# Reordering the engine streams at the entry of the up-projection: whole tiles, pieces, centres, taps and weight splits of pairs 0 and 1

A Trainium2 kernel in raw Bass, reviewed for correctness before it was run.

## The reference

~~~python
import jax, jax.numpy as jnp
from jax import lax
import numpy as np
D_MODEL = 1024
BATCH = 1
SEQ = 512
DEPTH = 1
DEC_BATCH = 1
DEC_SEQ = 512
PAST_LEN = 128
MIX_WIDTH = D_MODEL
MLA_WIDTH = MIX_WIDTH // 2
POOL_WIDTH = MIX_WIDTH - MLA_WIDTH
N_HEADS = 8
QK_NOPE_DIM = 64
QK_ROPE_DIM = 32
QK_HEAD_DIM = QK_NOPE_DIM + QK_ROPE_DIM
V_HEAD_DIM = MLA_WIDTH // N_HEADS
Q_LORA_RANK = D_MODEL // 4
KV_LORA_RANK = D_MODEL // 8
ROPE_THETA = 10000.0
Q_BLOCK = 128
POOL_WINDOWS = (2, 4, 8, 16)
N_POOL_GROUPS = len(POOL_WINDOWS)
POOL_GROUP_DIM = POOL_WIDTH // N_POOL_GROUPS
IN_WIDTH = Q_LORA_RANK + KV_LORA_RANK + QK_ROPE_DIM + POOL_WIDTH
D_FF = 2816
CONV_WIDTH = 3
PLE_DIM = 256
EPS = 1e-6
kernel_name = 'hybrid_mla_pool_encoder'
def _rmsnorm(x, g):
    xf = x.astype(jnp.float32)
    y = xf * lax.rsqrt(jnp.mean(xf * xf, axis=-1, keepdims=True) + EPS)
    return (y * g.astype(jnp.float32)).astype(x.dtype)
def _rope_tables(seq_len, dim, dtype):
    inv = 1.0 / (ROPE_THETA ** (np.arange(0, dim, 2, dtype=np.float32) / dim))
    ang = np.arange(seq_len, dtype=np.float32)[:, None] * inv[None, :]
    emb = np.concatenate([ang, ang], axis=-1)
    return jnp.asarray(np.cos(emb), dtype), jnp.asarray(np.sin(emb), dtype)
def _rope(x, cos, sin):
    half = x.shape[-1] // 2
    rot = jnp.concatenate([-x[..., half:], x[..., :half]], axis=-1)
    return x * cos + rot * sin
def _attend(q_nope, q_rope, k_nope, k_rope, v):
    B, S, H, dn = q_nope.shape
    nb = S // Q_BLOCK
    scale = QK_HEAD_DIM ** -0.5
    def block(args):
        qn, qr = args
        s = jnp.einsum('bqhd,bkhd->bhqk', qn, k_nope) + jnp.einsum('bqhd,bkd->bhqk', qr, k_rope)
        pr = jax.nn.softmax(s.astype(jnp.float32) * scale, axis=-1).astype(v.dtype)
        return jnp.einsum('bhqk,bkhd->bqhd', pr, v)
    qn_b = q_nope.reshape(B, nb, Q_BLOCK, H, dn).transpose(1, 0, 2, 3, 4)
    qr_b = q_rope.reshape(B, nb, Q_BLOCK, H, QK_ROPE_DIM).transpose(1, 0, 2, 3, 4)
    out = lax.map(block, (qn_b, qr_b))
    return out.transpose(1, 0, 2, 3, 4).reshape(B, S, H * V_HEAD_DIM)
def _multiscale_pool(u, pool_w, pool_scale):
    B, S, C = u.shape
    uf = u.astype(jnp.float32)
    cs = jnp.concatenate([jnp.zeros((B, 1, C), jnp.float32), jnp.cumsum(uf, axis=1)], axis=1)
    t = np.arange(S)
    means = []
    for g, w in enumerate(POOL_WINDOWS):
        lo = np.clip(t - w // 2, 0, S)
        hi = np.clip(t - w // 2 + w, 0, S)
        c = cs[:, :, g * POOL_GROUP_DIM:(g + 1) * POOL_GROUP_DIM]
        cnt = jnp.asarray((hi - lo).astype(np.float32))[None, :, None]
        means.append((c[:, hi] - c[:, lo]) / cnt)
    pooled = jnp.stack(means, axis=2)
    diff = (pooled - uf.reshape(B, S, N_POOL_GROUPS, POOL_GROUP_DIM)).astype(u.dtype)
    mixed = jnp.einsum('bsgc,gcd->bsgd', diff, pool_w).reshape(B, S, C)
    return mixed * pool_scale
def _dwconv3(h, conv_w, conv_b):
    hp = jnp.pad(h, ((0, 0), (1, 1), (0, 0)))
    return hp[:, :-2] * conv_w[0] + h * conv_w[1] + hp[:, 2:] * conv_w[2] + conv_b
def _layer(x, p, norm1, w_in, q_a_norm, w_q_b, kv_a_norm, w_kv_b, pool_w, pool_scale, w_out,
           norm2, w_up, conv_w, conv_b, w_down, norm3, w_ple_gate, b_ple_gate, w_ple_proj):
    B, S, _ = x.shape
    h = _rmsnorm(x, norm1) @ w_in
    o1 = Q_LORA_RANK
    o2 = o1 + KV_LORA_RANK
    o3 = o2 + QK_ROPE_DIM
    c_q, c_kv, k_rope, u = h[..., :o1], h[..., o1:o2], h[..., o2:o3], h[..., o3:]
    q = jnp.einsum('bsr,rhd->bshd', _rmsnorm(c_q, q_a_norm), w_q_b)
    kv = jnp.einsum('bsr,rhd->bshd', _rmsnorm(c_kv, kv_a_norm), w_kv_b)
    q_nope, q_rope = q[..., :QK_NOPE_DIM], q[..., QK_NOPE_DIM:]
    k_nope, v = kv[..., :QK_NOPE_DIM], kv[..., QK_NOPE_DIM:]
    cos, sin = _rope_tables(S, QK_ROPE_DIM, x.dtype)
    q_rope = _rope(q_rope, cos[:, None, :], sin[:, None, :])
    k_rope = _rope(k_rope, cos, sin)
    attn = _attend(q_nope, q_rope, k_nope, k_rope, v)
    pool = _multiscale_pool(u, pool_w, pool_scale)
    x = x + jnp.concatenate([attn, pool], axis=-1) @ w_out
    up = _dwconv3(_rmsnorm(x, norm2) @ w_up, conv_w, conv_b)
    gate, val = up[..., :D_FF], up[..., D_FF:]
    x = x + (jax.nn.silu(gate) * val) @ w_down
    g = jax.nn.sigmoid(_rmsnorm(x, norm3) @ w_ple_gate + b_ple_gate)
    x = x + (p @ w_ple_proj) * g
    return x
def _trunk(x, p, norm1, w_in, q_a_norm, w_q_b, kv_a_norm, w_kv_b, pool_w, pool_scale, w_out,
           norm2, w_up, conv_w, conv_b, w_down, norm3, w_ple_gate, b_ple_gate, w_ple_proj, final_norm):
    for i in range(DEPTH):
        x = _layer(x, p[i], norm1[i], w_in[i], q_a_norm[i], w_q_b[i], kv_a_norm[i], w_kv_b[i],
                   pool_w[i], pool_scale[i], w_out[i], norm2[i], w_up[i], conv_w[i], conv_b[i],
                   w_down[i], norm3[i], w_ple_gate[i], b_ple_gate[i], w_ple_proj[i])
    return _rmsnorm(x, final_norm)
def setup_inputs(seed: int = 0) -> dict:
    key = jax.random.key(seed)
    ks = jax.random.split(key, 24)
    f32 = jnp.float32
    def nrm(k, shape, fan_in):
        return jax.random.normal(k, shape, f32) * (fan_in ** -0.5)
    def gain(k, shape):
        return 1.0 + 0.05 * jax.random.normal(k, shape, f32)
    L = DEPTH
    return {
        'x_prompt': jax.random.normal(ks[0], (BATCH, SEQ, D_MODEL), f32),
        'x_sample': jax.random.normal(ks[1], (DEC_BATCH, DEC_SEQ, D_MODEL), f32),
        'p_prompt': jax.random.normal(ks[2], (DEPTH, BATCH, SEQ, PLE_DIM), f32),
        'p_sample': jax.random.normal(ks[3], (DEPTH, DEC_BATCH, DEC_SEQ, PLE_DIM), f32),
        'norm1': gain(ks[4], (L, D_MODEL)),
        'w_in': nrm(ks[5], (L, D_MODEL, IN_WIDTH), D_MODEL),
        'q_a_norm': gain(ks[6], (L, Q_LORA_RANK)),
        'w_q_b': nrm(ks[7], (L, Q_LORA_RANK, N_HEADS, QK_HEAD_DIM), Q_LORA_RANK),
        'kv_a_norm': gain(ks[8], (L, KV_LORA_RANK)),
        'w_kv_b': nrm(ks[9], (L, KV_LORA_RANK, N_HEADS, QK_NOPE_DIM + V_HEAD_DIM), KV_LORA_RANK),
        'pool_w': nrm(ks[10], (L, N_POOL_GROUPS, POOL_GROUP_DIM, POOL_GROUP_DIM), POOL_GROUP_DIM),
        'pool_scale': gain(ks[11], (L, POOL_WIDTH)),
        'w_out': nrm(ks[12], (L, MIX_WIDTH, D_MODEL), MIX_WIDTH),
        'norm2': gain(ks[13], (L, D_MODEL)),
        'w_up': nrm(ks[14], (L, D_MODEL, 2 * D_FF), D_MODEL),
        'conv_w': nrm(ks[15], (L, CONV_WIDTH, 2 * D_FF), CONV_WIDTH),
        'conv_b': 0.02 * jax.random.normal(ks[16], (L, 2 * D_FF), f32),
        'w_down': nrm(ks[17], (L, D_FF, D_MODEL), D_FF),
        'norm3': gain(ks[18], (L, D_MODEL)),
        'w_ple_gate': nrm(ks[19], (L, D_MODEL, D_MODEL), D_MODEL),
        'b_ple_gate': 0.02 * jax.random.normal(ks[20], (L, D_MODEL), f32),
        'w_ple_proj': nrm(ks[21], (L, PLE_DIM, D_MODEL), PLE_DIM),
        'final_norm': gain(ks[22], (D_MODEL,)),
    }
def reference(x_prompt, x_sample, p_prompt, p_sample, norm1, w_in, q_a_norm, w_q_b, kv_a_norm, w_kv_b,
              pool_w, pool_scale, w_out, norm2, w_up, conv_w, conv_b, w_down, norm3, w_ple_gate,
              b_ple_gate, w_ple_proj, final_norm):
    y_prompt = _trunk(x_prompt, p_prompt, norm1, w_in, q_a_norm, w_q_b, kv_a_norm, w_kv_b, pool_w,
                      pool_scale, w_out, norm2, w_up, conv_w, conv_b, w_down, norm3, w_ple_gate,
                      b_ple_gate, w_ple_proj, final_norm)
    y_sample = _trunk(x_sample, p_sample, norm1, w_in, q_a_norm, w_q_b, kv_a_norm, w_kv_b, pool_w,
                      pool_scale, w_out, norm2, w_up, conv_w, conv_b, w_down, norm3, w_ple_gate,
                      b_ple_gate, w_ple_proj, final_norm)
    return (y_prompt, y_sample)
_drawn_inputs = setup_inputs
def setup_inputs(seed=0):
    import zlib
    import numpy as np
    out = dict(_drawn_inputs(seed))
    spreads = {}
    factors = {'q_a_norm': 8.0,
     'kv_a_norm': 8.0,
     'conv_b': 18.047,
     'norm3': 200.0,
     'b_ple_gate': 200.0,
     'pool_scale': 8.0,
     'norm2': 6.879,
     'p_prompt': 2.794,
     'p_sample': 2.796,
     'w_ple_gate': 3.976,
     'w_ple_proj': 2.785}
    for name, (base, spread) in spreads.items():
        noise = np.random.default_rng([zlib.crc32(name.encode()), seed]).standard_normal(out[name].shape)
        drawn = base * np.exp(spread * noise) if base else spread * noise
        out[name] = __import__('jax').numpy.asarray(drawn.astype(out[name].dtype))
    for name, factor in factors.items():
        out[name] = (out[name] * factor).astype(out[name].dtype)
    return out
~~~

## The kernel before

This version passed the check below.

Parts that the change does not touch are left out, as marked.

~~~python
from contextlib import ExitStack
import numpy as np
import concourse.bass as bass
from concourse import mybir
F32 = mybir.dt.float32
F32R = mybir.dt.float32r
ACT = mybir.ActivationFunctionType
ALU = mybir.AluOpType
AX_X = mybir.AxisListType.X
P = 128
D = 1024
S = 512
NSEQ = 2
KT = D // P
TT = S // P
Q_RANK, KV_RANK, ROPE, NOPE, V_DIM, HEADS = 256, 128, 32, 64, 64, 8
HEAD = NOPE + ROPE
POOL_WINDOWS = (2, 4, 8, 16)
PAD = 8
UB = S + 2 * PAD
FF = 2816
FT = FF // P
NPAIR = FT // 2
EPS = 1e-6
LINE = 16
N1 = 4 * 2 * FT
N2, N3, GQ = N1 + KT, N1 + 2 * KT, N1 + 3 * KT
GKV, PSC, BG = GQ + 2, GQ + 3, GQ + 7
NF = BG + KT
NPAR = NF + KT
T_IN, T_POOL, T_ATT, T_OUT = 0, 6, 9, 17
POOL_TILE = {3: 2, 2: 3, 1: 4, 0: 7}
MIX_BANK = (6, 7, 4, 5, 6, 7, 6, 7)
T_UP = T_OUT + NSEQ * KT
T_DN = T_UP
NU = 7 * NPAIR
T_GATE = T_DN + NU
DN_G = (0, None, 2, None, None, 1, None)
DN_S = (None, 1, None, 2, 0, None, 3)
DN_W = ((0, 0), None, (1, 0), None, None, None, (1, 1))
DN_T = (None, 3, None, 1, 0, 2, None)
DN_FRESH = (0, 1, 4)
DN_ADD = ((1, 4), (1, 0), (0, 4), (0, 4), (0, 0), (1, 4))
# ... lines 44 to 47 left out
ACT_TURNED = (1, 3, 5, 7, 9)
ACT_SQUARES = 5
BANK = {"1": 0, "2": 0, "6": 1, "7": 1, "4": 1, "5": 2, "3": 2}
FRESH = ("1", "6", "5")
STEADY = ("1", "6", "5", "2", "7", "3", "4")
UP_SLOT = {"1": 0, "6": 1, "5": 2, "2": 3, "7": 0, "3": 1, "4": 2}
UP_COUNT = {"2": 1, "1": 2, "6": 3, "5": 4, "7": 5, "3": 6, "4": 7}
ENTRY = ("1", "5", "6", "2", "7", "3", "4")
PIECE = {"1": 0, "2": 4, "b": 8, "3": 12, "5": 16, "6": 20, "7": 24, "4": 28}
WHOLE_DONE = (1, 2, 4, 8)
def encoder(nc, x, p_in, w, y, consts):
    with ExitStack() as ctx:
        def sb(name, shape, dt=F32):
            return ctx.enter_context(nc.sbuf_tensor(name, shape, dt))
        def sem(name):
            return ctx.enter_context(nc.semaphore(name))
        par = sb("par", [P, LINE * -(-NPAR // LINE)])
        XT = sb("XT", [P, NSEQ * KT * S])
        XH = sb("XH", [P, NSEQ, KT, S], F32R)
        XL = sb("XL", [P, NSEQ, KT, S], F32R)
        XS = (1, 0)
        xt = XT[:, :].rearrange("p (s k t) -> p s k t", s=NSEQ, k=KT)
        R = sb("R", [P, NSEQ, S])
        ident = sb("ident", [P, P])
        ones = sb("ones", [P, P])
        WR = sb("WR", [P, 2, KT, P])
        WH = sb("WH", [P, 2, KT, P], F32R)
        WL = sb("WL", [P, 2, KT, P], F32R)
        diag = sb("diag", [P, TT, P])
        edge = sb("edge", [P, 4, 2 * PAD])
        V_COL, R_COL, SSX, NB, FS, FV, FR, HALF, CP = 0, 40, 80, 88, 100, 116, 124, 132, 140
        RS, RC = FS, FV
        col = sb("col", [P, LINE * -(-(CP + 32) // LINE)])
        SF = sb("SF", [P, LINE * -(-5124 // LINE)])
        with ExitStack() as tail:
            TL = tail.enter_context(nc.sbuf_tensor("TL", [P, 14 * D], F32))
        GHL = sb("GHL", [P, 2, 2, NSEQ, S], F32R)
        WDHL = sb("WDHL", [P, 2, 2, D], F32R)
        CHL = sb("CHL", [P, 2, 3, NSEQ, S], F32R)
        RB = sb("RB", [P, S])
        ones_r = sb("ones_r", [P, P], F32R)
        RH = sb("RH", [P, LINE], F32R)
        xtok = [v.rearrange("p (a d) -> p a d", a=TT) for v in (SF[:, 0:TT * D], TL[:, 0:TT * D])]
        prow = XT[:, 4096 - 512:4096].rearrange("p (a d) -> p a d", a=4)
        SQ = SF[:, 0:1024].rearrange("p (s t) -> p s t", s=NSEQ)
        SQT = SF[:, 1024:1536]
# ... lines 94 to 97 left out
        PD = XT[:, 0:4096].rearrange("p (s g t) -> p s g t", s=NSEQ, g=4)
        cs = XT[:, 4096:7168].rearrange("p (c s t) -> p c s t", c=3, s=NSEQ)
        PT = XT[:, :].rearrange("p (a k q) -> p a k q", a=4, k=TT)
        PB = [SF[:, 0:512], SF[:, 512:1024], SF[:, 4608:5120]]
        VB = [v.rearrange("p (k d) -> p k d", d=P) for v in (SF[:, 3072:4096], SF[:, 1536:2560])]
        QF = R
        QTMP = SQT
        DR = [SF[:, 2560:3072], diag[:, :, :].rearrange("p t q -> p (t q)")]
        QH, QL = GHL[:, 0], GHL[:, 1]
        KH = WDHL[:, 0].rearrange("p s (h t) -> p s h t", h=2)
        KL = WDHL[:, 1].rearrange("p s (h t) -> p s h t", h=2)
        AR = TL[:, 12 * D:14 * D].rearrange("p (a t) -> p a t", a=4)
        M1C = TL[:, 4 * D:6 * D].rearrange("p (a t) -> p a t", a=4)
        SB = XT[:, 0:4 * S].rearrange("p (a t) -> p a t", a=4)
        TB = XT[:, 4 * S:8 * S].rearrange("p (a t) -> p a t", a=4)
        SG = SF[:, 0:2048].rearrange("p (f s t) -> p f s t", f=2, s=NSEQ)
        CV = SF[:, 2048:3072].rearrange("p (s t) -> p s t", s=NSEQ)
        M5C = SF[:, 3072:4096].rearrange("p (f t) -> p f t", f=2)
        E1 = SF[:, 4096:5120].rearrange("p (f t) -> p f t", f=2)
        RAW = [WR, TL[:, 12 * D:14 * D].rearrange("p (a k m) -> p a k m", a=2, k=KT)]
        def quarter(f, r):
            return RAW[f][:, r // 2, 4 * (r % 2):4 * (r % 2) + 4, :]
        def s1_buf(f):
            return (RB[:, :], R[:, 1, :])[f].rearrange("p (k m) -> p k m", k=4)
        S2 = R[:, 0, :].rearrange("p (k m) -> p k m", k=4)
# ... lines 123 to 137 left out
        MOVE = {"1": (XH[:, 0, 0:4], XL[:, 0, 0:4]), "2": (XH[:, 0, 4:8], XL[:, 0, 4:8]),
# ... lines 139 to 141 left out
        RAWE = TL[:, 0:2 * D].rearrange("p (a k m) -> p a k m", a=2, k=KT)
        EWH, EWL = (WDHL[:, a].rearrange("p v (k m) -> p v k m", k=KT) for a in range(2))
        PTS = TL[:, 10 * D:12 * D].rearrange("p (a t) -> p a t", a=4)
        PTR = SF[:, 2048:4096].rearrange("p (a t) -> p a t", a=4)
        GH, GL = flat_g[:, 0], flat_g[:, 1]
        sq3 = [SF[:, 2052:2564], SF[:, 2564:3076]]
        ptok = TL[:, 8 * D:10 * D].rearrange("p (s t d) -> p s t d", s=NSEQ, t=TT)
        PLR = SF[:, 3076:3588].rearrange("p (a k m) -> p a k m", a=2, k=2)
        GZ = SF[:, 3588:4612].rearrange("p (a t) -> p a t", a=2)
        GS = [SF[:, 4612:5124], SF[:, 1540:2052]]
        PLH = WDHL[:, 0].rearrange("p k (a m) -> p a k m", m=P)
        PLL = WDHL[:, 1].rearrange("p k (a m) -> p a k m", m=P)
        PH, PL = (CHL[:, :, :, :, :].rearrange("p a c s t -> p (a c s t)")[:, b * D:(b + 2) * D].rearrange("p (k s t) -> p k s t", k=2, s=NSEQ)
                  for b in (0, 2))
        gain_row = TL[:, 0:D]
        OT = TL[:, D:4 * D].rearrange("p (a d) -> p a d", a=3)
        OUT1 = XT[:, XS[0] * KT * S:(XS[0] + 1) * KT * S].rearrange("p (a d) -> p a d", a=TT)
        ps = [ctx.enter_context(nc.psum_tensor(f"ps{b}", [P, 512], F32)) for b in range(8)]
        xt_dram = nc.dram_tensor("xt_scratch", (P, NSEQ * KT * S), F32, kind="Internal").ap()
        pt_dram = nc.dram_tensor("pt_scratch", (P, 4 * S), F32, kind="Internal").ap()
        g_dram = nc.dram_tensor("g_scratch", (P, 3 * NPAIR * S), F32, kind="Internal").ap().rearrange("p (j c) -> p j c", j=3)
        s_dram = nc.dram_tensor("s_scratch", (P, NPAIR * 4 * S), F32, kind="Internal").ap()
        t_dram = nc.dram_tensor("t_scratch", (P, NPAIR * 4 * S), F32, kind="Internal").ap()
# ... lines 165 to 312 left out
        def _(sp):
# ... lines 314 to 403 left out
            store_x2(3, 1, 7, 8)
            sp.wait_ge(uw_lo, 7)
            sp.wait_ge(w_lo, T_UP)
            for r in (1, 0, 2, 3):
# ... lines 408 to 425 left out
            for r, count in ((0, 10), (2, 12), (1, 13), (3, 14)):
                sp.wait_ge(uw_lo, count)
                load_raw(1, 1, r)
            sp.wait_ge(b_lo, 32)
# ... lines 430 to 436 left out
            def up_block(i, f, more=True, first=False):
                base = 7 * f
                if more:
                    sp.wait_ge(uw_lo, i * 14 + (base + UP_COUNT["7"]))
                    load_raw(i + 1, f, 0)
                    load_raw(i + 1, f, 2)
                    sp.wait_ge(uw_lo, i * 14 + (base + UP_COUNT["3"]))
                    load_raw(i + 1, f, 1)
                if f:
# ... lines 446 to 448 left out
                if more:
                    sp.wait_ge(uw_lo, i * 14 + (base + UP_COUNT["4"]))
                    load_raw(i + 1, f, 3)
                if f:
# ... lines 453 to 480 left out
            up_block(last, 0, more=False)
            sp.wait_ge(uw_lo, last * 14 + 7)
            for n in range(4):
                load_down(n)
            sp.wait_ge(uw_lo, last * 14 + 14)
            sp.wait_ge(g_out[0], 16 * last)
            for n in range(4):
# ... lines 488 to 549 left out
        def _(pe):
# ... lines 551 to 805 left out
            def out_tile(s, i, c, fresh=False, first=False):
# ... lines 807 to 811 left out
                for e, k in enumerate([4, 5, 6, 7, 0, 1, 2, 3]):
# ... lines 813 to 817 left out
                    if s and m == 2 and e == 3:
                        spread(B_X2, 4)
                    ins = mm3(pe, ps[c][:, :], WH[:, slot(n), k, :], WL[:, slot(n), k, :],
                              XH[:, s, k, :], XL[:, s, k, :], e == 0, e == KT - 1)
# ... lines 822 to 846 left out
            def product(kind, f, k_slot, ks=range(4), fresh=False):
                hi, lo = MOVE[kind]
                wh, wl = up_w(WH, k_slot), up_w(WL, k_slot)
                for k in ks:
# ... lines 851 to 854 left out
                if ks[-1] == 3:
                    ins.then_inc(m_done, 1)
            def whole(c, ks=range(KT)):
                s, val = divmod(c, 2)
                pe.wait_ge(uw_lo, 7 if val else 3)
                pe.wait_ge(x2_ready, KT + c + 5)
                for k in ks:
                    pe.wait_ge(b_lo, KT * s + k + 1)
                    hi, lo = (XH[:, s, k, :], XL[:, s, k, :]) if s == 0 or k >= 4 else (v[:, k, :] for v in MOVE["b"])
                    ins = mm3(pe, ps[c][:, :], EWH[:, val, k, :], EWL[:, val, k, :], hi, lo, k == 0, k == KT - 1)
                if ks[-1] == KT - 1:
                    ins.then_inc(m_done, 4 if c == 3 else 1)
            def entry(kind):
                idx = ENTRY.index(kind)
                pe.wait_ge(uw_lo, 8 + idx)
                if kind == "2":
                    pe.wait_ge(m_copied, copy_at(0, 0, 1, False))
# ... lines 872 to 876 left out
            def up(i, f):
                base, before = 7 * f, 4 * f - 8
                for kind in STEADY:
                    pe.wait_ge(uw_lo, i * 14 + (base + UP_COUNT[kind]))
                    if kind == "1":
                        pe.wait_ge(conv_done, i * 8 + (before + 1))
# ... lines 883 to 893 left out
            def down(n):
# ... lines 895 to 904 left out
                        else:
                            pe.wait_ge(dn_free, 4 * (p - 3) + m + 1)
                    ins = mm3(pe, ps[4 * (p % 2) + m][:, :], wh[:, m, :], wl[:, m, :], GH[:, n % 4, :], GL[:, n % 4, :],
                              k == 0 and p in DN_FRESH, k == NPAIR - 1, skip=True)
                    if k == NPAIR - 1:
                        ins.then_inc(dn_ready, 1)
                if k < NPAIR - 1:
                    ins.then_inc(dn_tile, 1)
            whole(0, range(0, 2))
            pe.wait_ge(sq_sum, 2 * KT - 1)
            pe.wait_ge(x_sq, ACT_SQUARES + 1)
            for t in range(TT):
                pe.matmul(ps[6][:, TT + t:TT + t + 1], SQ[:, 1, t * P:(t + 1) * P], ones[:, 0:1], start=True, stop=False)
                ins = pe.matmul(ps[6][:, TT + t:TT + t + 1], SQT[:, t * P:(t + 1) * P], ones[:, 0:1], start=False, stop=True)
            ins.then_inc(ss_ready, 1)
            whole(0, range(2, KT))
            spread(B_X2 + 1, 5)
            whole(1)
            entry("1")
            whole(2)
            whole(3)
            for kind in ENTRY[1:]:
                entry(kind)
            with pe.Fori(1, NPAIR) as i:
                up(i, 0)
                up(i, 1)
            for n in range(NU - 3):
                down(n)
            pe.wait_ge(sq_sum, 15 + 12)
            sums(6, 0).then_inc(ss_ready, 1)
            for n in range(NU - 3, NU):
                down(n)
            def gate(k):
# ... lines 938 to 1025 left out
        def _(act):
# ... lines 1027 to 1261 left out
            def ring_hi(n, more, free, count):
                act.wait_ge(ring_in[slot(n)], more * 8 + 16 * ((n - T_OUT) // 2 + 1))
                split_w_hi(act, n, free, count)
            def piece_hi(out, raw, free, count):
                act.wait_ge(free, count)
                act.activation(out, raw, ACT.Copy).then_inc(b_hi, 1)
# ... lines 1268 to 1277 left out
            for m in range(KT - 2):
# ... lines 1279 to 1283 left out
                if m >= 2:
                    for k in range(2 * m - 4, 2 * m - 2):
                        piece_hi(XH[:, 0, k, :], xt[:, XS[0], k, :], t_ready, k + 1)
            up_hi(quarter(1, 0), raw_in[1][0], 32, wo_ready, 2 * KT - 1, 0)
            up_hi(s1_buf(1), ws_ready, 2, wo_ready, 2 * KT - 1, 1)
            up_hi(S2, ws_ready, 6, wo_ready, 2 * KT, 2)
            act.wait_ge(x2_ready, 2 * KT)
# ... lines 1291 to 1293 left out
            def copy_m1(i, f, steady=True):
                act.wait_ge(m_done, done_at("1", i, f, steady))
                if steady:
                    act.wait_ge(m_summed, i * 6 + (3 * f - 3))
                act.activation(E1[:, f, :], ps[4 * f][:, :], ACT.Copy).then_inc(m_copied, 1 if steady else 2)
            def copy_m5(i, f, steady=True):
                act.wait_ge(m_done, done_at("5", i, f, steady))
                if steady:
                    act.wait_ge(m_summed, i * 6 + (3 * f - 3))
# ... lines 1303 to 1305 left out
            def centre(out, bank, val, f):
                act.activation(out, ps[4 * f + bank][:, :], ACT.Identity, scale=taps_of(1, val, f), bias=taps_of(3, val, f)).then_inc(tap1, 1)
            def gate0(i, f, steady=True, copied=False):
                act.wait_ge(cp_ready, i + 1)
                act.wait_ge(m_done, done_at("2", i, f, steady))
                if steady:
                    act.wait_ge(g_out[f], i * 16)
# ... lines 1313 to 1321 left out
            def gate1(i, f, steady=True):
                act.wait_ge(m_done, done_at("3", i, f, steady))
                centre(SG[:, f, 1, :], 2, 0, f)
            def val0(i, f, steady=True):
                act.wait_ge(m_done, done_at("4", i, f, steady))
                act.wait_ge(g_ready, i * 4 + 2 * f)
                centre(CV[:, 0, :], 1, 1, f)
            def silu(i, f, s):
                act.wait_ge(conv_done, i * 8 + (4 * f + 2 * s + 1))
                act.activation(SG[:, f, s, :], SG[:, f, s, :], ACT.Silu).then_inc(silu_done, 1)
            def whole_centre(c):
                out = (SG[:, 0, 0, :], CV[:, 1, :], SG[:, 0, 1, :], CV[:, 0, :])[c]
                bank, val = (0, 3, 2, 1)[c], c % 2
                act.wait_ge(m_done, WHOLE_DONE[bank])
                centre(out, bank, val, 0)
            for k in range(KT):
                piece_hi((MOVE["b"][0][:, k, :] if k < 4 else XH[:, 1, k, :]), xt[:, XS[1], k, :], t_ready, KT + k + 1)
            for k in range(4):
                piece_hi(XH[:, 1, k, :], xt[:, XS[0], k, :], t_ready, 2 * KT + k + 1)
            copy_m1(0, 1, False)
            up_hi(quarter(1, 2), ws_ready, 4, m_done, entry_at("1"), 0)
            for k in range(4):
                piece_hi(MOVE["6"][0][:, k, :], xt[:, XS[0], k, :], t_ready, 2 * KT + 4 + k + 1)
            act.wait_ge(cp_ready, 1)
            whole_centre(0)
            copy_m5(0, 1, False)
            up_hi(s1_buf(0), ws_ready, 8, m_done, entry_at("5"), 1)
            for k in range(4):
                piece_hi(MOVE["7"][0][:, k, :], xt[:, XS[1], k, :], tp_ready, k + 1)
            up_hi(quarter(1, 3), raw_in[1][1], 32, m_done, entry_at("6"), 2)
            whole_centre(1)
            for k in range(4):
                piece_hi(MOVE["4"][0][:, k, :], xt[:, XS[0], 4 + k, :], t4_ready, k + 1)
            up_hi(quarter(0, 1), raw_in[0][1], 64, m_done, entry_at("2"), 3)
            up_hi(quarter(0, 0), raw_in[0][0], 64, m_done, entry_at("7"), 0)
            for c in range(2, 4):
                whole_centre(c)
            up_hi(S2, ws_ready, 10, m_done, entry_at("3"), 1)
            silu(0, 0, 0)
            silu(0, 0, 1)
            gate0(0, 1, False)
            up_hi(s1_buf(0), ws_ready, 9, m_done, entry_at("4"), 2)
            val1(0, 1, False)
            gate1(0, 1, False)
            silu(0, 1, 0)
            val0(0, 1, False)
            copy_m1(1, 0)
            silu(0, 1, 1)
            def up_block(i, f, more=True, copied=False):
                n, raws = i + f, 4 * (1 - f)
                if not copied:
                    copy_m1(i, f)
                up_hi(quarter(f, 2), ws_ready, i * 8 + (4 * f + 3), m_done, i * 14 + up_at("1", f), UP_SLOT["7"])
                up_hi(quarter(f, 1), ws_ready, i * 8 + (4 * f + 4), m_done, i * 14 + up_at("6", f), UP_SLOT["3"])
                copy_m5(i, f)
                up_hi(quarter(f, 3), raw_in[f][1], i * 32 + 32, m_done, i * 14 + up_at("5", f), UP_SLOT["4"])
                gate0(i, f, copied=copied)
                if more:
                    up_hi(quarter(1 - f, 1), raw_in[1 - f][1], n * 32 + 32, m_done, i * 14 + up_at("2", f), UP_SLOT["2"])
                    up_hi(quarter(1 - f, 0), raw_in[1 - f][0], n * 32 + 32, m_done, i * 14 + up_at("7", f), UP_SLOT["1"])
                val1(i, f)
                gate1(i, f)
                if more:
                    up_hi(S2, ws_ready, i * 8 + (4 * f + 6), m_done, i * 14 + up_at("3", f), UP_SLOT["6"])
                silu(i, f, 0)
                val0(i, f)
                if more:
                    up_hi(s1_buf(1 - f), ws_ready, i * 8 + (4 * f + 5), m_done, i * 14 + up_at("4", f), UP_SLOT["5"])
                silu(i, f, 1)
            up_block(1, 0, copied=True)
            up_block(1, 1)
# ... lines 1393 to 1397 left out
            def down_w(n):
                act.wait_ge(wd_in[n % 4], 16 * (n // 4 + 2))
                if n < 4:
                    act.wait_ge(m_done, last * 14 + up_at("2734"[n], 1))
                else:
                    act.wait_ge(*unit_done(n - 4))
                act.activation(up_w(WH, d_slot(n)), up_w(WR, d_slot(n)), ACT.Copy).then_inc(w_hi, 1)
            def down_g(n):
                act.wait_ge(g_in[n % 4], 16 * (n // 4 + 2))
                if n < 4:
                    act.wait_ge(m_done, last * 14 + up_at("6", 1))
                else:
                    act.wait_ge(*unit_done(n - 4))
                act.activation(GH[:, n % 4, :], AR[:, n % 4, :], ACT.Copy).then_inc(g_hi, 1)
            copy_m1(last, 1)
            up_hi(quarter(1, 2), ws_ready, last * 8 + 7, m_done, last * 14 + up_at("1", 1), UP_SLOT["7"])
            up_hi(quarter(1, 1), ws_ready, last * 8 + 8, m_done, last * 14 + up_at("6", 1), UP_SLOT["3"])
            copy_m5(last, 1)
            up_hi(quarter(1, 3), raw_in[1][1], last * 32 + 32, m_done, last * 14 + up_at("5", 1), UP_SLOT["4"])
            gate0(last, 1)
            down_w(0)
            down_g(0)
# ... lines 1420 to 1424 left out
            down_g(2)
            silu(last, 1, 0)
            val0(last, 1)
            down_w(3)
            down_g(3)
            silu(last, 1, 1)
            def m1_copy(m):
                act.wait_ge(dn_ready, m + 1)
# ... lines 1433 to 1520 left out
        def _(dve):
# ... lines 1522 to 1556 left out
            def mean(out, total, n, done=None):
                dve.tensor_scalar(out, total, 1.0 / n, EPS, ALU.mult, ALU.add).then_inc(done, 1)
            def diagonal(q, cols):
                dve.wait_ge(col_ready, cols)
                if q:
# ... lines 1562 to 1819 left out
            def norm_x2(s, m):
                dve.wait_ge(rb_ready, B_X2 + s + 1)
                piece = s * (1 + m // 4 + m // 7)
                dve.wait_ge(x2_out[piece], 16 if piece > 1 else 32)
                dve.scalar_tensor_tensor(xt[:, XS[s], m, :], xt[:, XS[s], m, :], par[:, N2 + m:N2 + m + 1], ps[4 + s][:, :],
                                         ALU.mult, ALU.mult).then_inc(t_ready, 1)
            def piece_lo(kind, k, raw):
                dve.wait_ge(b_hi, PIECE[kind] + k + 1)
                hi, lo = MOVE[kind]
                dve.tensor_tensor(lo[:, k, :], raw, f32(hi[:, k, :]), ALU.subtract).then_inc(b_lo, 1)
            def up_lo(raw, k_slot, count):
                dve.wait_ge(uw_hi, count)
                dve.tensor_tensor(up_w(WL, k_slot), raw, f32(up_w(WH, k_slot)), ALU.subtract).then_inc(uw_lo, 1)
            def norm2(s):
                dve.wait_ge(ss_ready, 4 + s)
# ... lines 1835 to 1842 left out
            for m in range(KT):
# ... lines 1844 to 1846 left out
                if m == 0:
                    norm2(0)
                    diagonal(B_X2, 5)
                if m < 2:
                    dve.wait_ge(uw_hi, 3 + 4 * m)
                    dve.tensor_tensor(EWL[:, m], RAWE[:, m], f32(EWH[:, m]), ALU.subtract).then_inc(uw_lo, 3 + m)
                if 2 <= m < 6:
                    for k in range(2 * m - 4, 2 * m - 2):
                        norm_x2(0, k)
                    for k in range(2 * m - 4, 2 * m - 2):
                        piece_lo("12"[k // 4], k % 4, xt[:, XS[0], k, :])
                if m == 6:
                    up_lo(quarter(1, 0), 0, 8)
                    up_lo(s1_buf(1), 1, 9)
            up_lo(S2, 2, 10)
            norm2(1)
            up_lo(quarter(1, 1), 3, 11)
            diagonal(B_X2 + 1, 6)
            def low_x2(m):
                if m == 0:
                    dve.wait_ge(pt_out, 16)
                piece_lo("b3"[m // 4], m % 4, xt[:, XS[1], m, :])
            def sum_t1(k):
                dve.wait_ge(t_ready, KT + k + 1)
                dve.wait_ge(b_lo, PIECE["1"] + k + 1)
                dve.tensor_tensor(xt[:, XS[0], k, :], xt[:, XS[1], k, :], xt[:, XS[0], k, :], ALU.subtract).then_inc(t_ready, 1)
            def sum_t2(k):
                dve.wait_ge(t_ready, 2 * KT + k + 1)
                dve.wait_ge(b_lo, PIECE["5"] + k + 1)
                dve.tensor_tensor(xt[:, XS[0], k, :], xt[:, XS[1], 4 + k, :], xt[:, XS[0], k, :], ALU.subtract).then_inc(t_ready, 1)
            def sum_t3(k):
                dve.wait_ge(b_lo, PIECE["b"] + k + 1)
                dve.tensor_tensor(xt[:, XS[1], k, :], xt[:, XS[1], 4 + k, :], xt[:, XS[1], k, :], ALU.subtract).then_inc(tp_ready, 1)
            for m in range(KT):
                norm_x2(1, m)
                if m >= 2:
                    low_x2(m - 2)
            for k in range(4):
# ... lines 1885 to 1887 left out
                else:
                    piece_lo("5", k - 2, xt[:, XS[0], k - 2, :])
            for k in range(4):
                sum_t2(k)
                if k < 2:
                    piece_lo("5", 2 + k, xt[:, XS[0], 2 + k, :])
                else:
                    piece_lo("6", k - 2, xt[:, XS[0], k - 2, :])
            def add_u2(i, f, steady=True):
                dve.wait_ge(m_done, done_at("6", i, f, steady))
                dve.wait_ge(m_copied, copy_at(0, i, f, steady))
                dve.tensor_tensor(ps[4 * f + 1][:, :], ps[4 * f + 1][:, :], E1[:, f, :], ALU.add).then_inc(m_summed, 1 if steady else 2)
            def add_v(i, f, steady=True):
                dve.wait_ge(m_copied, copy_at(1, i, f, steady))
                dve.wait_ge(m_summed, sum_at(0, i, f, steady))
                dve.tensor_tensor(ps[4 * f + 2][:, :], ps[4 * f + 1][:, :], M5C[:, f, :], ALU.add).then_inc(m_summed, 1 if steady else 2)
            def add_c22(i, f, steady=True):
                dve.wait_ge(m_done, done_at("7", i, f, steady))
                if steady:
                    dve.wait_ge(conv_done, i * 8 + (4 * f - 6))
                dve.tensor_tensor(ps[4 * f + 3][:, :], ps[4 * f + 1][:, :], M5C[:, f, :], ALU.add).then_inc(m_summed, 1 if steady else 2)
            def taps_of(q, val, f):
                return col[:, CP + 2 * (2 * q + val) + f:CP + 2 * (2 * q + val) + f + 1]
            def tap_left(i, f, c):
                val, bank = c % 2, (0, 3, 2, 1)[c]
                out = (SG[:, f, 0], CV[:, 1], SG[:, f, 1], CV[:, 0])[c]
                dve.wait_ge(tap1, i * 8 + (4 * f + c + 1))
                dve.scalar_tensor_tensor(out[:, 1:S], ps[4 * f + bank][:, 0:S - 1], taps_of(0, val, f), out[:, 1:S],
                                         ALU.mult, ALU.add).then_inc(tap0, 1)
            def tap_right(i, f, c):
                val, bank = c % 2, (0, 3, 2, 1)[c]
                out = (SG[:, f, 0], CV[:, 1], SG[:, f, 1], CV[:, 0])[c]
                dve.wait_ge(tap0, i * 8 + (4 * f + c + 1))
                dve.scalar_tensor_tensor(out[:, 0:S - 1], ps[4 * f + bank][:, 1:S], taps_of(2, val, f), out[:, 0:S - 1],
                                         ALU.mult, ALU.add).then_inc(conv_done, 1)
            def product(i, f, s):
                dve.wait_ge(silu_done, i * 4 + (2 * f + s + 1))
                dve.wait_ge(conv_done, i * 8 + (4 * f + (4, 2)[s]))
                dve.tensor_tensor(SG[:, f, s, :], SG[:, f, s, :], CV[:, s, :], ALU.mult).then_inc(g_ready, 1)
            for k in range(4):
                sum_t3(k)
                if k < 2:
                    piece_lo("6", 2 + k, xt[:, XS[0], 2 + k, :])
                else:
                    if k == 2:
                        up_lo(quarter(1, 2), 0, 12)
                    piece_lo("7", k - 2, xt[:, XS[1], k - 2, :])
            add_u2(0, 1, False)
            piece_lo("7", 2, xt[:, XS[1], 2, :])
            add_v(0, 1, False)
            up_lo(s1_buf(0), 1, 13)
            piece_lo("7", 3, xt[:, XS[1], 3, :])
            for c in range(2):
                tap_left(0, 0, c)
                tap_right(0, 0, c)
            add_c22(0, 1, False)
            for k in range(2):
                piece_lo("4", k, xt[:, XS[0], 4 + k, :])
            up_lo(quarter(1, 3), 2, 14)
            for k in range(2, 4):
                piece_lo("4", k, xt[:, XS[0], 4 + k, :])
            up_lo(quarter(0, 1), 3, 15)
            up_lo(quarter(0, 0), 0, 16)
            for c in range(2, 4):
                tap_left(0, 0, c)
                tap_right(0, 0, c)
            up_lo(S2, 1, 17)
            product(0, 0, 1)
            product(0, 0, 0)
            tap_left(0, 1, 0)
            tap_right(0, 1, 0)
            up_lo(s1_buf(0), 2, 18)
            for c in range(1, 4):
                tap_left(0, 1, c)
                tap_right(0, 1, c)
            def up_block(i, f, more=True, behind=False):
                base = 7 * f
                up_lo(quarter(f, 2), UP_SLOT["7"], i * 14 + (base + 5))
                add_u2(i, f)
                if not behind:
                    up_lo(quarter(f, 1), UP_SLOT["3"], i * 14 + (base + 6))
                add_v(i, f)
                if behind:
                    up_lo(quarter(f, 1), UP_SLOT["3"], i * 14 + (base + 6))
                up_lo(quarter(f, 3), UP_SLOT["4"], i * 14 + (base + 7))
                if more:
                    up_lo(quarter(1 - f, 1), UP_SLOT["2"], i * 14 + (base + 8))
                add_c22(i, f)
                if behind:
                    product(0, 1, 1)
                    product(0, 1, 0)
                tap_left(i, f, 0)
                if more:
                    up_lo(quarter(1 - f, 0), UP_SLOT["1"], i * 14 + (base + 9))
                tap_right(i, f, 0)
                tap_left(i, f, 1)
                if more:
                    up_lo(S2, UP_SLOT["6"], i * 14 + (base + 10))
                tap_right(i, f, 1)
                tap_left(i, f, 2)
                if more:
                    up_lo(s1_buf(1 - f), UP_SLOT["5"], i * 14 + (base + 11))
                tap_right(i, f, 2)
                tap_left(i, f, 3)
                product(i, f, 1)
                tap_right(i, f, 3)
                product(i, f, 0)
            up_block(1, 0, behind=True)
            up_block(1, 1)
            with dve.Fori(2, NPAIR - 1) as i:
# ... lines 1998 to 2004 left out
            def down_gl(n):
                dve.wait_ge(g_hi, n + 1)
                dve.tensor_tensor(GL[:, n % 4, :], AR[:, n % 4, :], f32(GH[:, n % 4, :]), ALU.subtract).then_inc(g_lo, 1)
            up_lo(quarter(1, 2), UP_SLOT["7"], last * 14 + 12)
            add_u2(last, 1)
            up_lo(quarter(1, 1), UP_SLOT["3"], last * 14 + 13)
            add_v(last, 1)
            up_lo(quarter(1, 3), UP_SLOT["4"], last * 14 + 14)
            add_c22(last, 1)
            tap_left(last, 1, 0)
            down_wl(0)
            down_gl(0)
            tap_right(last, 1, 0)
            tap_left(last, 1, 1)
            tap_right(last, 1, 1)
            down_wl(1)
            down_gl(1)
            tap_left(last, 1, 2)
            tap_right(last, 1, 2)
            down_wl(2)
            down_gl(2)
            tap_left(last, 1, 3)
            product(last, 1, 1)
            tap_right(last, 1, 3)
            product(last, 1, 0)
            down_wl(3)
# ... lines 2031 to 2152 left out
        def _(pool):
# ... lines 2154 to 2268 left out
            with pool.Fori(0, KT) as m:
                squares(0, m, x2_ready, m + 1, m + 1)
            root(B_X2, 4, 5)
            place_taps(0, first=True)
            for r in range(2):
                pool.wait_ge(raw_in[1][r], 32)
            combine(s1_buf(1), quarter(1, 2), quarter(1, 3), ALU.add, 2, step=2)
            combine(quarter(1, 2), quarter(1, 0), quarter(1, 2), ALU.subtract, 4, step=2)
            combine(S2, s1_buf(1), quarter(1, 0), ALU.subtract, 6, step=2)
            combine(s1_buf(0), quarter(1, 1), S2, ALU.subtract, 8, step=2)
            with pool.Fori(0, KT - 1) as m:
                squares(1, m, x2_ready, m + (KT + 1), m + (KT + 1))
            root(B_X2 + 1, 4, 6)
            pool.wait_ge(b_lo, PIECE["7"] + 4)
            for k in range(4):
                pool.tensor_tensor(xt[:, XS[0], 4 + k, :], xt[:, XS[0], 4 + k, :], xt[:, XS[0], k, :], ALU.subtract).then_inc(t4_ready, 1)
            pool.wait_ge(uw_lo, 13)
            pool.wait_ge(b_lo, 32)
            def up_sums(i, f, paired=False):
                n, base, wide = i * 8, 4 * f, 7 * f
                for r in range(2):
                    pool.wait_ge(raw_in[f][r], i * 32 + 32)
                pool.wait_ge(uw_lo, i * 14 + (wide - 8))
                combine(s1_buf(f), quarter(f, 2), quarter(f, 3), ALU.add, n + (base + 1))
                pool.wait_ge(uw_lo, i * 14 + (wide - 4))
                combine(S2, s1_buf(f), quarter(f, 0), ALU.subtract, n + (base + 2))
                combine(quarter(f, 2), quarter(f, 0), quarter(f, 2), ALU.subtract, n + (base + 3))
                if paired:
                    s_pair_copied(i - 1)
                pool.wait_ge(uw_lo, i * 14 + (wide + 1))
                combine(quarter(f, 1), quarter(f, 1), S2, ALU.subtract, n + (base + 4))
            def sum_s(out, a, b, op, count):
                pool.tensor_tensor(out, a, b, op).then_inc(s_sum, 1)
                pool.wait_ge(s_sum, count)
            def sum_t(out, a, b, count):
                pool.tensor_tensor(out, a, b, ALU.subtract).then_inc(t_sum, 1)
                pool.wait_ge(t_sum, count)
            def s_early(i):
                pool.wait_ge(s_out, i * 16)
                pool.wait_ge(g_ready, i * 4 + 2)
                sum_s(SB[:, 2, :], SG[:, 0, 1, :], SG[:, 0, 0, :], ALU.subtract, i * 4 + 1)
            def s_early_copied(i):
# ... lines 2311 to 2316 left out
                pool.wait_ge(g_ready, i * 4 + 4)
                sum_s(SB[:, 0, :], SB[:, 0, :], SG[:, 1, 0, :], ALU.add, i * 4 + 2)
                sum_s(SB[:, 1, :], SB[:, 0, :], SB[:, 3, :], ALU.subtract, i * 4 + 3)
            def s_pair(i):
                pool.wait_ge(g_ready, i * 4 + 4)
                sum_s(SB[:, 0, :], SG[:, 0, 0, :], SG[:, 1, 0, :], ALU.add, i * 4 + 2)
                sum_s(SB[:, 1, :], SB[:, 0, :], SG[:, 0, 1, :], ALU.subtract, i * 4 + 3)
            def s_late(i):
                sum_s(SB[:, 3, :], SG[:, 1, 1, :], SB[:, 1, :], ALU.subtract, i * 4 + 4)
            def t_sums(i):
                pool.wait_ge(t_in, i * 16 + 16)
                sum_t(TB[:, 0, :], TB[:, 1, :], TB[:, 0, :], i * 4 + 1)
                sum_t(TB[:, 1, :], TB[:, 3, :], TB[:, 1, :], i * 4 + 2)
                sum_t(TB[:, 3, :], TB[:, 3, :], TB[:, 0, :], i * 4 + 3)
                sum_t(TB[:, 2, :], TB[:, 2, :], TB[:, 3, :], i * 4 + 4)
            up_sums(1, 0)
            s_early_copied(0)
            place_taps(1)
            up_sums(1, 1, paired=True)
            s_late(0)
            up_sums(2, 0)
            s_early(1)
            t_sums(0)
            place_taps(2)
            with pool.Fori(2, NPAIR - 1) as i:
                s_pair(i - 1)
                up_sums(i, 1)
                s_late(i - 1)
                up_sums(i + 1, 0)
                s_early(i)
                t_sums(i - 1)
                place_taps(i + 1)
            s_pair(NPAIR - 2)
            up_sums(NPAIR - 1, 1)
            s_late(NPAIR - 2)
            t_sums(NPAIR - 2)
# ... lines 2353 to 2386 left out
_WEIGHTS = ["norm1", "w_in", "q_a_norm", "w_q_b", "kv_a_norm", "w_kv_b", "pool_w", "pool_scale", "w_out", "norm2",
# ... lines 2388 to 2400 left out
def kernel(**inputs):
# ... lines 2402 to 2405 left out
    def dram(name, a):
        a = np.ascontiguousarray(a)
        arrays[f"in_{name}"] = a
        return nc.dram_tensor(f"in_{name}", a.shape, mybir.dt.from_np(a.dtype), kind="ExternalInput").ap()
# ... lines 2410 to 2413 left out
    y = [nc.dram_tensor(f"out_{i}", (S, D), F32, kind="ExternalOutput").ap() for i in range(NSEQ)]
# ... lines 2415 to 2418 left out
~~~

## The change

The change reschedules the transition from the second norm into the seven-product up-projection so that each engine meets its inputs with less waiting. PE runs the second spread earlier. ACT takes the "7" pieces, the whole centres and the first gate ahead of later weight splits, and DVE puts the low pieces and weight splits ahead of sums and taps. The last two taps of pair 0's second half move into the first `up_block`, and Pool starts the next raw sums later so that they do not compete with DVE.

~~~diff
--- before.py
+++ after.py
@@ -916,10 +916,11 @@
             for t in range(TT):
                 pe.matmul(ps[6][:, TT + t:TT + t + 1], SQ[:, 1, t * P:(t + 1) * P], ones[:, 0:1], start=True, stop=False)
                 ins = pe.matmul(ps[6][:, TT + t:TT + t + 1], SQT[:, t * P:(t + 1) * P], ones[:, 0:1], start=False, stop=True)
             ins.then_inc(ss_ready, 1)
-            whole(0, range(2, KT))
+            whole(0, range(2, 6))
             spread(B_X2 + 1, 5)
+            whole(0, range(6, KT))
             whole(1)
             entry("1")
             whole(2)
             whole(3)
@@ -1343,24 +1344,27 @@
             for k in range(4):
                 piece_hi(MOVE["6"][0][:, k, :], xt[:, XS[0], k, :], t_ready, 2 * KT + 4 + k + 1)
             act.wait_ge(cp_ready, 1)
             whole_centre(0)
+            act.wait_ge(m_done, WHOLE_DONE[3])
+            for k in range(3):
+                piece_hi(MOVE["7"][0][:, k, :], xt[:, XS[1], k, :], tp_ready, k + 1)
             copy_m5(0, 1, False)
             up_hi(s1_buf(0), ws_ready, 8, m_done, entry_at("5"), 1)
-            for k in range(4):
-                piece_hi(MOVE["7"][0][:, k, :], xt[:, XS[1], k, :], tp_ready, k + 1)
+            piece_hi(MOVE["7"][0][:, 3, :], xt[:, XS[1], 3, :], tp_ready, 4)
+            whole_centre(1)
             up_hi(quarter(1, 3), raw_in[1][1], 32, m_done, entry_at("6"), 2)
-            whole_centre(1)
-            for k in range(4):
+            for c in range(2, 4):
+                whole_centre(c)
+            for k in range(3):
                 piece_hi(MOVE["4"][0][:, k, :], xt[:, XS[0], 4 + k, :], t4_ready, k + 1)
+            silu(0, 0, 0)
+            piece_hi(MOVE["4"][0][:, 3, :], xt[:, XS[0], 7, :], t4_ready, 4)
             up_hi(quarter(0, 1), raw_in[0][1], 64, m_done, entry_at("2"), 3)
             up_hi(quarter(0, 0), raw_in[0][0], 64, m_done, entry_at("7"), 0)
-            for c in range(2, 4):
-                whole_centre(c)
+            gate0(0, 1, False)
+            silu(0, 0, 1)
             up_hi(S2, ws_ready, 10, m_done, entry_at("3"), 1)
-            silu(0, 0, 0)
-            silu(0, 0, 1)
-            gate0(0, 1, False)
             up_hi(s1_buf(0), ws_ready, 9, m_done, entry_at("4"), 2)
             val1(0, 1, False)
             gate1(0, 1, False)
             silu(0, 1, 0)
@@ -1859,10 +1863,10 @@
                     up_lo(quarter(1, 0), 0, 8)
                     up_lo(s1_buf(1), 1, 9)
             up_lo(S2, 2, 10)
             norm2(1)
+            diagonal(B_X2 + 1, 6)
             up_lo(quarter(1, 1), 3, 11)
-            diagonal(B_X2 + 1, 6)
             def low_x2(m):
                 if m == 0:
                     dve.wait_ge(pt_out, 16)
                 piece_lo("b3"[m // 4], m % 4, xt[:, XS[1], m, :])
@@ -1931,44 +1935,45 @@
                 else:
                     if k == 2:
                         up_lo(quarter(1, 2), 0, 12)
                     piece_lo("7", k - 2, xt[:, XS[1], k - 2, :])
-            add_u2(0, 1, False)
             piece_lo("7", 2, xt[:, XS[1], 2, :])
-            add_v(0, 1, False)
             up_lo(s1_buf(0), 1, 13)
             piece_lo("7", 3, xt[:, XS[1], 3, :])
+            add_u2(0, 1, False)
+            add_v(0, 1, False)
             for c in range(2):
                 tap_left(0, 0, c)
                 tap_right(0, 0, c)
+            up_lo(quarter(1, 3), 2, 14)
             add_c22(0, 1, False)
-            for k in range(2):
-                piece_lo("4", k, xt[:, XS[0], 4 + k, :])
-            up_lo(quarter(1, 3), 2, 14)
-            for k in range(2, 4):
+            for k in range(4):
                 piece_lo("4", k, xt[:, XS[0], 4 + k, :])
             up_lo(quarter(0, 1), 3, 15)
             up_lo(quarter(0, 0), 0, 16)
             for c in range(2, 4):
                 tap_left(0, 0, c)
                 tap_right(0, 0, c)
             up_lo(S2, 1, 17)
+            up_lo(s1_buf(0), 2, 18)
             product(0, 0, 1)
             product(0, 0, 0)
-            tap_left(0, 1, 0)
-            tap_right(0, 1, 0)
-            up_lo(s1_buf(0), 2, 18)
-            for c in range(1, 4):
+            for c in range(2):
                 tap_left(0, 1, c)
                 tap_right(0, 1, c)
             def up_block(i, f, more=True, behind=False):
                 base = 7 * f
                 up_lo(quarter(f, 2), UP_SLOT["7"], i * 14 + (base + 5))
                 add_u2(i, f)
                 if not behind:
                     up_lo(quarter(f, 1), UP_SLOT["3"], i * 14 + (base + 6))
+                if behind:
+                    tap_left(0, 1, 2)
+                    tap_right(0, 1, 2)
                 add_v(i, f)
                 if behind:
+                    tap_left(0, 1, 3)
+                    tap_right(0, 1, 3)
                     up_lo(quarter(f, 1), UP_SLOT["3"], i * 14 + (base + 6))
                 up_lo(quarter(f, 3), UP_SLOT["4"], i * 14 + (base + 7))
                 if more:
                     up_lo(quarter(1 - f, 1), UP_SLOT["2"], i * 14 + (base + 8))
@@ -2281,18 +2286,20 @@
             root(B_X2 + 1, 4, 6)
             pool.wait_ge(b_lo, PIECE["7"] + 4)
             for k in range(4):
                 pool.tensor_tensor(xt[:, XS[0], 4 + k, :], xt[:, XS[0], 4 + k, :], xt[:, XS[0], k, :], ALU.subtract).then_inc(t4_ready, 1)
-            pool.wait_ge(uw_lo, 13)
+            pool.wait_ge(uw_lo, 16)
             pool.wait_ge(b_lo, 32)
-            def up_sums(i, f, paired=False):
+            def up_sums(i, f, paired=False, late=0):
                 n, base, wide = i * 8, 4 * f, 7 * f
                 for r in range(2):
                     pool.wait_ge(raw_in[f][r], i * 32 + 32)
                 pool.wait_ge(uw_lo, i * 14 + (wide - 8))
                 combine(s1_buf(f), quarter(f, 2), quarter(f, 3), ALU.add, n + (base + 1))
                 pool.wait_ge(uw_lo, i * 14 + (wide - 4))
                 combine(S2, s1_buf(f), quarter(f, 0), ALU.subtract, n + (base + 2))
+                if late:
+                    pool.wait_ge(uw_lo, late)
                 combine(quarter(f, 2), quarter(f, 0), quarter(f, 2), ALU.subtract, n + (base + 3))
                 if paired:
                     s_pair_copied(i - 1)
                 pool.wait_ge(uw_lo, i * 14 + (wide + 1))
@@ -2328,9 +2335,9 @@
                 sum_t(TB[:, 0, :], TB[:, 1, :], TB[:, 0, :], i * 4 + 1)
                 sum_t(TB[:, 1, :], TB[:, 3, :], TB[:, 1, :], i * 4 + 2)
                 sum_t(TB[:, 3, :], TB[:, 3, :], TB[:, 0, :], i * 4 + 3)
                 sum_t(TB[:, 2, :], TB[:, 2, :], TB[:, 3, :], i * 4 + 4)
-            up_sums(1, 0)
+            up_sums(1, 0, late=18)
             s_early_copied(0)
             place_taps(1)
             up_sums(1, 1, paired=True)
             s_late(0)
~~~

## The check

The check is the build for the chip, then a run in the instruction-level simulator with its race detector on. The run must end, and the outputs must be finite and agree with the reference within bounds. The ways it can end:

A. it passes
B. a data race: two accesses to the same memory (SBUF, PSUM or DRAM) that nothing orders, a PSUM bank conflict among them
C. a semaphore race: a wait that different increments can meet, or an increment or clear that is not ordered with a wait and can change what the wait sees
D. deadlock or hang: instructions wait on each other for ever, whether the build finds the cycle, the simulator stops, or the run times out
E. NaN or inf turns up in an output or on the way
F. wrong values: finite, but they differ from the reference by more than the check allows
G. a read of memory that was never written or still holds another tile's data, or an access out of bounds
H. the build refuses the kernel: no space, an operand or instruction that the hardware rules do not allow, or a check of the builder such as low-precision accumulation
I. the chip stops the program with an error

## The review, before the run

**Counters kept by position.** ACT issues `up_hi` in the old order: `quarter(1,2)` 12, `s1_buf(0)` 13, `quarter(1,3)` 14, `quarter(0,1)` 15, `quarter(0,0)` 16, `S2` 17, `s1_buf(0)` 18. DVE's `up_lo` calls follow the same order, so `uw_lo` still matches `8 + idx` in `entry` and `UP_COUNT` in `up`. Pieces stay in the order 7 then 4 on both engines, so `PIECE` holds. `tap1` runs whole centres 0–3, then `gate0`, `val1`, `gate1`, `val0`. `m_summed` still runs u2, v, c22. All safe.

**Early "7" pieces.** `copy_m5` (m_done 9) used to precede them. The new `act.wait_ge(m_done, WHOLE_DONE[3])` waits for 8, the end of `whole(3)`. That covers every reader of `EWH`, `EWL` and `MOVE["b"]`. The seven `MOVE` operands stay live over all pairs, so "7" should not share with "5". DVE's low halves follow through `b_hi`. Safe, although the `MOVE` lines are partly hidden.

**PE split of `whole(0)`.** Only `range(6, KT)` ends at `KT-1`, so `m_done` is incremented once. The spread targets bank 5 while `whole(0)` accumulates in bank 0. `diagonal(B_X2 + 1, 6)` needs Pool's root, which waits on nothing that the delayed `up_lo(quarter(1, 1), 3, 11)` provides. Safe.

**Pool.** `uw_lo` 16 needs ACT's `quarter(0,0)` split, which has no dependence on combine 9 or 10. `late=18` comes after combines 9 and 10, which are what splits 17 and 18 need. No cycle. The later start of `s1_buf(0)` only strengthens its reuse guard.

**CV and SG reuse.** `product(0, 0, 1)` and `product(0, 0, 0)` still come before DVE needs `val1` or `val0` of (0,1). `val0` waits `g_ready` 2. `silu(0,0,0)` needs `conv_done` 1, given before DVE waits for the last "4" piece. `silu(0,0,1)` needs 3, given before DVE waits for split 17. Safe.

**Moved taps of (0,1): the place that deserves the least trust.** Before `up_block(1, 0, behind=True)`, DVE now runs only `for c in range(2)` for (0,1). `conv_done` is therefore 4 from (0,0) plus 2, which is 6. Taps 2 and 3 now sit inside `up_block`, after its first statement `up_lo(quarter(f, 2), UP_SLOT["7"], i * 14 + (base + 5))`. For i=1, f=0 that statement waits for `uw_hi` 19.

On ACT, the unchanged tail after `silu(0, 1, 0)` is `val0(0, 1, False)`, `copy_m1(1, 0)`, `silu(0, 1, 1)`, and then `up_block(1, 0, copied=True)`. The 19th `uw_hi` increment is the first `up_hi(quarter(f, 2), ...)` of that block, because the entry sequence ends at 18. Before reaching it, ACT must pass `silu(0, 1, 1)`, whose wait is `conv_done >= 4*1 + 2*1 + 1 = 7`.

The seventh `conv_done` increment is `tap_right(0, 1, 2)`, which DVE issues only after the `uw_hi` 19 wait and after `add_u2(1, 0)`. So ACT holds at `conv_done` 6 of 7 while DVE holds at `uw_hi` 18 of 19.

No other code shown increments either semaphore out of turn. Only `tap_right` raises `conv_done`. The steady offsets, such as PE's `conv_done, i * 8 + (before + 1)`, confirm that it starts at zero with four per half. The old order completed all four (0,1) taps before `up_block`, so `silu(0, 1, 1)` could pass.

PE can still run "1", "6", "5" of (1,0) as far as their weights allow. It then needs `uw_lo` 19 for "7", which never comes. Pool and SP eventually stop behind it. Nothing earlier looks like a race that would be reported first.

A 1%, B 2%, C 1%, D 94%, E 0.5%, F 0.5%, G 0.5%, H 0.3%, I 0.2%.

Forecast: D

## The result

The version deadlocked.

~~~text
DeadlockException: Deadlock detected!
simulate(): machine quiescent with 8 timeline(s) still parked — deadlock:
  core 0 I-205: parked on SemWait { wait: SyncWait { sync_type: semaphore, id: 223, ant_name: Some("uw_lo"), wait_mode: sem_ge_imm, wait_value: Some(19), wait_reg: None }, receive_overhead_ns: 0 }
  core 0 I-6006: parked on SemWait { wait: SyncWait { sync_type: semaphore, id: 229, ant_name: Some("conv_done"), wait_mode: sem_ge_imm, wait_value: Some(7), wait_reg: None }, receive_overhead_ns: 8 }
  core 0 I-6008: parked on DeviceAcquire { device: Engine { engine: Activation, component: WAIT_STAGE }, role: OTHER, parts: DeviceParts { mask: 65535, mode: 0 } }
  core 0 I-8061: parked on SemWait { wait: SyncWait { sync_type: semaphore, id: 222, ant_name: Some("uw_hi"), wait_mode: sem_ge_imm, wait_value: Some(19), wait_reg: None }, receive_overhead_ns: 7 }
  core 0 I-8063: parked on DeviceAcquire { device: Engine { engine: DVE, component: WAIT_STAGE }, role: OTHER, parts: DeviceParts { mask: 65535, mode: 0 } }
  core 0 I-9463: parked on SemWait { wait: SyncWait { sync_type: semaphore, id: 229, ant_name: Some("conv_done"), wait_mode: sem_ge_imm, wait_value: Some(8), wait_reg: None }, receive_overhead_ns: 35 }
  core 0 I-9466: parked on DeviceAcquire { device: Engine { engine: Pool, component: WAIT_STAGE }, role: OTHER, parts: DeviceParts { mask: 65535, mode: 0 } }
  core 0 I-9815: parked on SemWait { wait: SyncWait { sync_type: semaphore, id: 223, ant_name: Some("uw_lo"), wait_mode: sem_ge_reg, wait_value: None, wait_reg: Some("PE_tmp_3255") }, receive_overhead_ns: 12 }
  Core 0: DVE waits for ACT, ACT waits for DVE.
  The program has branches, so an instruction said to be still to come may never run.
  Core 0: DVE is stuck at I-8061 (TensorTensor, kernel.py:1836): uw_hi (Sem222) is 18 and must be >= 19. ACT I-6009 (Activation, kernel.py:1272) would add 1, but comes 2 instructions after I-6006, where ACT is stuck; 37 more instructions would add to it.
  Core 0: ACT is stuck at I-6006 (Activation, kernel.py:1332): conv_done (Sem229) is 6 and must be >= 7. DVE I-8068 (TensorScalarPtr, kernel.py:1925) would add 1, but comes 4 instructions after I-8061, where DVE is stuck; 25 more instructions would add to it.
  Core 0: PL is stuck at I-9463 (TensorCopy, kernel.py:2269): conv_done (Sem229) is 6 and must be >= 8. DVE I-8068 (TensorScalarPtr, kernel.py:1925) would add 1, but comes 4 instructions after I-8061, where DVE is stuck; 25 more instructions would add to it.
[cut]
~~~

## The repair

A later version passed the same check. Against the failing version:

~~~diff
--- before.py
+++ after.py
@@ -1364,26 +1364,27 @@
             gate0(0, 1, False)
             silu(0, 0, 1)
             up_hi(S2, ws_ready, 10, m_done, entry_at("3"), 1)
             up_hi(s1_buf(0), ws_ready, 9, m_done, entry_at("4"), 2)
             val1(0, 1, False)
             gate1(0, 1, False)
             silu(0, 1, 0)
             val0(0, 1, False)
             copy_m1(1, 0)
-            silu(0, 1, 1)
             def up_block(i, f, more=True, copied=False):
                 n, raws = i + f, 4 * (1 - f)
                 if not copied:
                     copy_m1(i, f)
                 up_hi(quarter(f, 2), ws_ready, i * 8 + (4 * f + 3), m_done, i * 14 + up_at("1", f), UP_SLOT["7"])
                 up_hi(quarter(f, 1), ws_ready, i * 8 + (4 * f + 4), m_done, i * 14 + up_at("6", f), UP_SLOT["3"])
                 copy_m5(i, f)
+                if copied:
+                    silu(0, 1, 1)
                 up_hi(quarter(f, 3), raw_in[f][1], i * 32 + 32, m_done, i * 14 + up_at("5", f), UP_SLOT["4"])
                 gate0(i, f, copied=copied)
                 if more:
                     up_hi(quarter(1 - f, 1), raw_in[1 - f][1], n * 32 + 32, m_done, i * 14 + up_at("2", f), UP_SLOT["2"])
                     up_hi(quarter(1 - f, 0), raw_in[1 - f][0], n * 32 + 32, m_done, i * 14 + up_at("7", f), UP_SLOT["1"])
                 val1(i, f)
                 gate1(i, f)
                 if more:
                     up_hi(S2, ws_ready, i * 8 + (4 * f + 6), m_done, i * 14 + up_at("3", f), UP_SLOT["6"])
~~~

## Which parts matter

Each of these was run through the same check:

- only the part of the repair at lines 1373 to 1373 (from `silu(0, 1, 1)`) of the failing version: deadlocked, as before
- only the part of the repair at lines 1381 to 1381 (from `up_hi(quarter(f, 3), raw_in[f][1], i * 32 + 32, m_done, i * 14 + up_at`) of the failing version: deadlocked, as before

## Why

**Cause.** The change took two taps of pair 0's second half out of the DVE entry sequence and put them inside `up_block(1, 0, behind=True)`. ACT's `silu(0, 1, 1)` needs the first of them, and it stayed in front of ACT's `up_block(1, 0, copied=True)`.

**ACT, in code order.**
- The entry weight splits bring `uw_hi` to 18.
- Then come `val1(0, 1, False)`, `gate1(0, 1, False)`, `silu(0, 1, 0)`, `val0(0, 1, False)`, `copy_m1(1, 0)` and `silu(0, 1, 1)`.
- After these, `up_block(1, 0, copied=True)` starts with `up_hi(quarter(f, 2), ...)`, which is the 19th `uw_hi` increment.

**DVE, in code order.**
- The loop `for c in range(2):` over `tap_left(0, 1, c)` and `tap_right(0, 1, c)` ends the entry. `conv_done` is then 4 + 2 = 6.
- `up_block(1, 0, behind=True)` starts with `up_lo(quarter(f, 2), UP_SLOT["7"], i * 14 + (base + 5))`, which waits for `uw_hi` 14 + 5 = 19.
- `add_u2(i, f)`, `tap_left(0, 1, 2)` and `tap_right(0, 1, 2)` follow. That last tap is the seventh `conv_done` increment.

**The circle.** `silu(0, 1, 1)` waits for `conv_done` of 0·8 + (4·1 + 2·1 + 1) = 7. The increment lies behind DVE's wait for `uw_hi` 19, and that increment lies behind the silu. The tool gives the same numbers: "uw_hi (Sem222) is 18 and must be >= 19" and "conv_done (Sem229) is 6 and must be >= 7". Before the change, all four (0,1) taps preceded DVE's `up_block(1, 0, behind=True)`.

**The other parked instructions.** Pool waits for `conv_done` 8, which needs the other moved tap. The code at that line is not printed. I-205 waits for `uw_lo` 19, which fits SP's `i * 14 + (base + UP_COUNT["7"])` at i = 1, f = 0. I-9815 also waits on `uw_lo`, with a PE register whose value is not printed. All three are consequences, because neither semaphore can rise.

**The repair.** It is one move in two places. `silu(0, 1, 1)` leaves its old place and reappears under `if copied:` after `copy_m5(i, f)`. ACT now issues splits 19 and 20 and the M5 copy before it waits for `conv_done` 7. DVE can therefore take split 19, do `add_u2(1, 0)` and run tap 2. The dependency circle is gone, so this cures the fault and does not merely hide it. The new silu still comes before DVE's `product(0, 1, 1)`, which needs its result.

**The partial runs.** Each part alone deadlocked, so both are needed.
- With only the insertion, the early silu remains and so does the original circle.
- With only the removal, `silu(0, 1, 1)` is never issued. By reading, `product(0, 1, 1)` waits for `silu_done` 4 when three have been given. The next silu, (1,0,0), needs `conv_done` 9, from a tap behind that product.

The tool text of those two runs is not shown, so where each stopped is a reading.

**Unrelated lines.** The rest of the change survives unaltered in the passing version: the PE split of `whole(0)`, the earlier "7" pieces, the earlier centres and `gate0`, and Pool's `uw_lo` 16 and `late=18`.

**Not settled.** The evidence does not show whether the silu had to go as late as after `copy_m5`. By the waits above, a place just after the first `up_hi` of that block would also break this circle (not run).

## On a chip

The same hang would occur on a chip, because ACT and DVE each wait for an increment that stands behind the other's wait in an in-order stream. This rests on the code's order and counts, and on the Trainium skill's "Debugging Trainium Hangs", which lists unsatisfiable semaphore waits as a usual cause of kernel hangs; no chip run is shown.

## The review in hindsight

The review was right in letter and cause. The deciding step was to carry `conv_done` as a number across the moved taps ("4 from (0,0) plus 2, which is 6"). It then set that beside the silu's required 7 and DVE's required `uw_hi` 19, and placed both increments in their engines' code order. Its prediction, "ACT holds at `conv_done` 6 of 7 while DVE holds at `uw_hi` 18 of 19", is what the tool printed.

It also cleared other parts of the change, such as the early "7" pieces, the split of `whole(0)` and the Pool waits. The repaired version keeps all of these and passes. Its statement that PE would stop for want of `uw_lo` 19 agrees with a PE wait on that semaphore in the report, though the register's value is not printed. No real flaw shows.

## What to carry to other kernels

When work moves across a block boundary on one engine, list every wait in the other engines' streams that counts its increments, and check where each stands relative to what the moved work now waits behind. Carry the semaphore values as numbers at the boundary on both engines: here 6 against 7 on one side and 18 against 19 on the other. A consumer that sits before the instruction that feeds the producer's new predecessor closes a circle, even though every total still matches. Moving such a consumer means deleting the old call as well as adding the new one; each half alone still deadlocked here.
